# Prologue rework: first-layer scale loads moved earlier, normalised tiles staged through one PSUM bank, first norm and c_act copies rescheduled

A Trainium2 kernel in raw Bass, reviewed for correctness before it was run.

## The reference

~~~python
import jax, jax.numpy as jnp
from jax import lax
import numpy as np
D_MODEL = 1024
BATCH = 1
SEQ = 512
DEPTH = 2
MIX_WIDTH = D_MODEL
CONV_WIDTH = MIX_WIDTH // 2
CONV_GROUPS = 8
CONV_K = 3
RET_HEADS = 4
RET_WIDTH = MIX_WIDTH - CONV_WIDTH
RET_HEAD_DIM = RET_WIDTH // RET_HEADS
CHUNK = 128
D_FF = 4 * D_MODEL
ROPE_BASE = 10000.0
EPS = 1e-6
N_MOD = 6
IN_SIZES = (CONV_WIDTH, CONV_WIDTH, CONV_WIDTH, RET_WIDTH, RET_WIDTH, RET_WIDTH, RET_WIDTH)
IN_COLS = sum(IN_SIZES)
IN_SPLITS = [int(s) for s in np.cumsum(IN_SIZES)[:-1]]
kernel_name = "hybrid_shortconv_retention_adaln_trunk"
def rms_norm(x, g):
    xf = x.astype(jnp.float32)
    y = xf * lax.rsqrt(jnp.mean(xf * xf, axis=-1, keepdims=True) + EPS)
    return (y * g.astype(jnp.float32)).astype(x.dtype)
def rope_tables(t, d):
    inv_freq = ROPE_BASE ** (-jnp.arange(0, d, 2, dtype=jnp.float32) / d)
    ang = jnp.arange(t, dtype=jnp.float32)[:, None] * inv_freq[None, :]
    return jnp.cos(ang), jnp.sin(ang)
def apply_rope(u, cos, sin):
    half = u.shape[-1] // 2
    u1, u2 = u[..., :half], u[..., half:]
    cs, sn = cos[None, :, None, :], sin[None, :, None, :]
    return jnp.concatenate([u1 * cs - u2 * sn, u1 * sn + u2 * cs], axis=-1)
def short_conv(u, w):
    return lax.conv_general_dilated(
        u, w[:, None, :].astype(u.dtype), window_strides=(1,),
        padding=[(CONV_K - 1, 0)], dimension_numbers=('NWC', 'WIO', 'NWC'),
        feature_group_count=u.shape[-1])
def retention_chunkwise(q, k, v):
    b, t, h, d = q.shape
    n = t // CHUNK
    log_g = jnp.log1p(-jnp.exp2(-5.0 - jnp.arange(h, dtype=jnp.float32)))
    idx = jnp.arange(CHUNK, dtype=jnp.float32)
    diff = idx[:, None] - idx[None, :]
    causal = diff >= 0
    inner_decay = jnp.where(causal[None],
                            jnp.exp(log_g[:, None, None] * jnp.where(causal, diff, 0.0)[None]),
                            0.0)
    xi = jnp.exp(log_g[:, None] * (idx + 1.0)[None])
    zeta = jnp.exp(log_g[:, None] * (CHUNK - 1.0 - idx)[None])
    chunk_decay = jnp.exp(log_g * CHUNK)
    qc = q.reshape(b, n, CHUNK, h, d)
    kc = k.reshape(b, n, CHUNK, h, d)
    vc = v.reshape(b, n, CHUNK, h, d)
    scores = jnp.einsum('bnihd,bnjhd->bnhij', qc, kc) * inner_decay[None, None]
    inner = jnp.einsum('bnhij,bnjhe->bnihe', scores, vc)
    kv = jnp.einsum('bnjhd,bnjhe,hj->nbhde', kc, vc, zeta)
    def step(state, kv_n):
        return state * chunk_decay[None, :, None, None] + kv_n, state
    _, states = lax.scan(step, jnp.zeros((b, h, d, d), jnp.float32), kv)
    cross = jnp.einsum('bnihd,nbhde,hi->bnihe', qc, states, xi)
    return (inner + cross).reshape(b, t, h, d)
def setup_inputs(seed: int = 0) -> dict:
    key = jax.random.key(seed)
    ks = jax.random.split(key, 14)
    f32 = jnp.float32
    x = jax.random.normal(ks[0], (BATCH, SEQ, D_MODEL), f32)
    c = jax.random.normal(ks[1], (BATCH, D_MODEL), f32)
    norm1_g = 1.0 + 0.05 * jax.random.normal(ks[2], (DEPTH, D_MODEL), f32)
    w_in = jax.random.normal(ks[3], (DEPTH, D_MODEL, IN_COLS), f32) * D_MODEL ** -0.5
    conv_w = jax.random.normal(ks[4], (DEPTH, CONV_K, CONV_WIDTH), f32) * CONV_K ** -0.5
    ret_norm_g = 1.0 + 0.05 * jax.random.normal(ks[5], (DEPTH, RET_WIDTH), f32)
    w_out = jax.random.normal(ks[6], (DEPTH, MIX_WIDTH, D_MODEL), f32) * MIX_WIDTH ** -0.5
    norm2_g = 1.0 + 0.05 * jax.random.normal(ks[7], (DEPTH, D_MODEL), f32)
    w_up = jax.random.normal(ks[8], (DEPTH, D_MODEL, D_FF), f32) * D_MODEL ** -0.5
    w_down = jax.random.normal(ks[9], (DEPTH, D_FF, D_MODEL), f32) * D_FF ** -0.5
    w_ada = jax.random.normal(ks[10], (DEPTH, D_MODEL, N_MOD * D_MODEL), f32) * (0.5 * D_MODEL ** -0.5)
    b_ada = 0.02 * jax.random.normal(ks[11], (DEPTH, N_MOD * D_MODEL), f32)
    final_g = 1.0 + 0.05 * jax.random.normal(ks[12], (D_MODEL,), f32)
    return {"x": x, "c": c, "norm1_g": norm1_g, "w_in": w_in, "conv_w": conv_w,
            "ret_norm_g": ret_norm_g, "w_out": w_out, "norm2_g": norm2_g,
            "w_up": w_up, "w_down": w_down, "w_ada": w_ada, "b_ada": b_ada,
            "final_g": final_g}
def reference(x, c, norm1_g, w_in, conv_w, ret_norm_g, w_out, norm2_g,
              w_up, w_down, w_ada, b_ada, final_g):
    b, t, _ = x.shape
    cos, sin = rope_tables(t, RET_HEAD_DIM)
    c_act = jax.nn.silu(c)
    for l in range(DEPTH):
        mod = (c_act @ w_ada[l] + b_ada[l])[:, None, :]
        sh1, sc1, g1, sh2, sc2, g2 = jnp.split(mod, N_MOD, axis=-1)
        h = rms_norm(x, norm1_g[l]) * (1.0 + sc1) + sh1
        proj = h @ w_in[l]
        cb, cc, cu, q, k, v, gr = jnp.split(proj, IN_SPLITS, axis=-1)
        y_conv = cb * short_conv(cc * cu, conv_w[l])
        qh = apply_rope(q.astype(jnp.float32).reshape(b, t, RET_HEADS, RET_HEAD_DIM), cos, sin)
        kh = apply_rope(k.astype(jnp.float32).reshape(b, t, RET_HEADS, RET_HEAD_DIM), cos, sin)
        kh = kh * (RET_HEAD_DIM ** -0.5)
        vh = v.astype(jnp.float32).reshape(b, t, RET_HEADS, RET_HEAD_DIM)
        o = retention_chunkwise(qh, kh, vh)
        mu = jnp.mean(o, axis=-1, keepdims=True)
        var = jnp.mean(jnp.square(o - mu), axis=-1, keepdims=True)
        o = ((o - mu) * lax.rsqrt(var + EPS)).reshape(b, t, RET_WIDTH)
        o = (o * ret_norm_g[l].astype(jnp.float32)).astype(x.dtype)
        y_ret = jax.nn.silu(gr) * o
        mix = jnp.concatenate([y_conv, y_ret], axis=-1) @ w_out[l]
        x = x + g1 * mix
        h2 = rms_norm(x, norm2_g[l]) * (1.0 + sc2) + sh2
        x = x + g2 * (jnp.square(jax.nn.relu(h2 @ w_up[l])) @ w_down[l])
    return rms_norm(x, final_g)
_drawn_inputs = setup_inputs
def setup_inputs(seed=0):
    import zlib
    import numpy as np
    out = dict(_drawn_inputs(seed))
    spreads = {}
    factors = {'ret_norm_g': 5.365}
    for name, (base, spread) in spreads.items():
        noise = np.random.default_rng([zlib.crc32(name.encode()), seed]).standard_normal(out[name].shape)
        drawn = base * np.exp(spread * noise) if base else spread * noise
        out[name] = __import__('jax').numpy.asarray(drawn.astype(out[name].dtype))
    for name, factor in factors.items():
        out[name] = (out[name] * factor).astype(out[name].dtype)
    return out
~~~

## The kernel before

This version passed the check below.

Parts that the change does not touch are left out, as marked.

~~~python
from contextlib import ExitStack
import concourse.bass as bass
from concourse import mybir
P = 128
D = 1024
T = 512
DEPTH = 2
KT = D // P
HEADS = 4
EPS = 1e-6
SLOTS = 4
UNITS = 100
STEPS = UNITS // SLOTS
MODS = 6 * KT
TOKEN_TILES = T // P
HALVES = (slice(0, T // 2), slice(T // 2, T))
WHOLE = slice(0, T)
HALVES_D = (slice(0, D // 2), slice(D // 2, D))
SQ_MIX, SQ_MLP = 4 + 2 * 4, 6 + 2 * 2
SQ = SQ_MIX + SQ_MLP
FIRST_MODS = 2 * KT
HALF_TILES = 16
U_V, U_QK, U_HEAD, U_OUT = 0, 4, 12, 28
U_UP = (36, 68)
U_DOWN = (52, 84)
EA_QK, EA_HEAD, EA_UP = 0, 8, (16, 32)
EA = 48
ED_HEAD, ED_OUT, ED_DOWN = 0, 8, (20, 28)
ED = 38
XS_H, XS_Y, XS_H2, XS_U = 0, 16, 24, (40, 56)
XS = 72
C_G1, C_G2, C_CONV, C_RET = 0, 8, 16, 28
PARAMS = 32
M_GATE1, M_SH2, M_SC2, M_GATE2 = range(2 * KT, MODS, KT)
F32 = mybir.dt.float32
F32R = mybir.dt.float32r
ALU = mybir.AluOpType
ACT = mybir.ActivationFunctionType
AX_X = mybir.AxisListType.X
def trunk(nc, xT, c_cols, weights, ada, params, bias, final_g, identity, tables, outT):
    with ExitStack() as ctx:
        def sb(name, shape, dt=F32):
            return ctx.enter_context(nc.sbuf_tensor(name, shape, dt))
        def sem(name):
            return ctx.enter_context(nc.semaphore(name))
        arena_at = -(-nc.sbuf_base // 32) * 32
        arena = sb("arena", [P, 16, D])
        over = [arena_at]
        def view(name, shape, dt=F32):
            size = 4
# ... lines 51 to 97 left out
        sc_sum = sb("sc_sum", [P, KT])
        sc_bias = sb("sc_bias", [P, KT])
        warm = sb("warm", [P, 1])
        gm = sb("gm", [P, 2, KT])
        eps = sb("eps", [P, 1])
        vsum = sb("vsum", [P, HEADS])
        ones = sb("ones", [P, P])
        mean_d = sb("mean_d", [P, 1])
        mean_e = sb("mean_e", [P, P], F32R)
        buf_a = sb("buf_a", [P, 2, T])
        buf_b = sb("buf_b", [P, 2, T])
        ring = [buf_a[:, 0, :], buf_a[:, 1, :], buf_b[:, 0, :], buf_b[:, 1, :]]
        ssum = sb("ssum", [P, T])
        std = sb("std", [P, TOKEN_TILES])
        rstd = sb("rstd", [P, TOKEN_TILES])
        z = sb("z", [P, T + 2])
        ps = ctx.enter_context(nc.psum_tensor("ps", [P, 8, T], F32))
        S_BANK = (4, 5, 6, 6)
        S_COL = (0, 0, 0, 256)
        S_AT = (0, 512, 896, 1152)
        STAT, RMS, O = 4, 5, 7
        OUT_BANK = ((6, 7, 0, 1), (2, 3, 6, 7))
        QK_BANK = (6, 7, 2, 3)
        DOWN_BANK = ((2, 3), (6, 7))
        rinv = ps[:, RMS, :]
        c_row = ps[:, 6:8, :].rearrange("p a t -> p (a t)")
        squared = [ps[:, i, :] for i in range(4)]
        c_in, par_in, rope_in, decay_in = sem("c_in"), sem("par_in"), sem("rope_in"), sem("decay_in")
        x_in = [sem(f"x_in{i}") for i in range(2)]
        sh_in = [sem(f"sh_in{i}") for i in range(KT)]
        sc_in = [sem(f"sc_in{i}") for i in range(KT)]
        w_in = [sem(f"w_in{i}") for i in range(SLOTS)]
        ada_in = [sem(f"ada_in{i}") for i in range(SLOTS)]
        consts = sem("consts")
        c_exp, c_step, c_ps, c_ready = sem("c_exp"), sem("c_step"), sem("c_ps"), sem("c_ready")
        w_hi_done = sem("w_hi_done")
        w_lo_done = sem("w_lo_done")
        pe_half = sem("pe_half")
        pe_unit = sem("pe_unit")
        ada_done = sem("ada_done")
        x_squared, x_added = sem("x_squared"), sem("x_added")
        sh_product, sh_summed, sh_ready = sem("sh_product"), sem("sh_summed"), sem("sh_ready")
        sc_summed = sem("sc_summed")
        mod_added = sem("mod_added")
        evac_act = sem("evac_act")
        evac_dve = sem("evac_dve")
        xs_hi, xs_lo = sem("xs_hi"), sem("xs_lo")
        sq_ready = sem("sq_ready")
        ssum_added = sem("ssum_added")
        ssum_clear = sem("ssum_clear")
        stat_ps, norm_std, norm_r, rinv_ps = sem("stat_ps"), sem("norm_std"), sem("norm_r"), sem("rinv_ps")
        gm_ready = sem("gm_ready")
        xr_ready = sem("xr_ready")
        rope_step = sem("rope_step")
        rope_done = sem("rope_done")
# ... lines 153 to 162 left out
        out_ready, out_done = sem("out_ready"), sem("out_done")
        block = ctx.enter_context(nc.Block())
        def below(value, limit, size=1):
            return nc.s_assert_within(value, 0, limit - size,
                                      skip_runtime_bounds_check_because="under If(l < DEPTH - 1) or If(h < HEADS - 1)")
        @block.sync
        def _(sp):
            def load_weight(l, step, j):
                u = l * UNITS + step * SLOTS + (SLOTS + j)
                sp.wait_ge(w_lo_done, u + 1)
                sp.dma_start(w_raw[:, j, :], weights[bass.ds(below(u, DEPTH * UNITS), 1), :, :].rearrange("a p n -> p (a n)")
                             ).then_inc(w_in[j], 16)
            def load_ada(b, slot, since):
                sp.wait_ge(ada_done, b + (SLOTS - since + 1))
                sp.dma_start(ada_raw[:, slot, :],
                             ada[bass.ds(below(b + FIRST_MODS, DEPTH * MODS), 1), :, :].rearrange("a p n -> p (a n)")
                             ).then_inc(ada_in[slot], 16)
            def load_step(l, step, adas, b, since=SLOTS):
                for j in range(SLOTS):
                    load_weight(l, step, j)
                    for a in range(j * adas // SLOTS, (j + 1) * adas // SLOTS):
                        load_ada(b + a, a % since, since)
            sp.dma_start(c_col[:, 0, :], c_cols).then_inc(c_in, 16)
            sp.dma_start(ident[:], identity).then_inc(c_in, 16)
            for i in range(2):
                sp.dma_start(x[:, 4 * i:4 * i + 4, :], xT[4 * i:4 * i + 4, :, :].rearrange("k p t -> p k t")
                             ).then_inc(x_in[i], 16)
            for j in range(SLOTS):
                sp.dma_start(w_raw[:, j, :], weights[j, :, :]).then_inc(w_in[j], 16)
            sp.dma_start(par[:], params).then_inc(par_in, 16)
            sp.dma_start(bia[:], bias).then_inc(par_in, 16)
            sp.dma_start(fin_g[:], final_g).then_inc(par_in, 16)
            for i in range(KT):
                sp.dma_start(arena[:, 2 * i, :], ada[2 * i, :, :]).then_inc(sh_in[i], 16)
                sp.dma_start(arena[:, 2 * i + 1, :], ada[2 * i + 1, :, :]).then_inc(sc_in[i], 16)
            sp.wait_ge(w_lo_done, 2 * SLOTS)
            with sp.Fori(0, DEPTH) as l:
                b0 = l * MODS
                for j in range(SLOTS):
                    load_weight(l, 0, j)
                with sp.If(l < 1):
                    at = slice(HEADS * T, HEADS * T + 2 * T)
                    sp.dma_start(tab[:, at], tables[:, at]).then_inc(rope_in, 16)
                for j in range(SLOTS):
                    load_ada(b0 + j, j, SLOTS)
                with sp.If(l < 1):
                    at = slice(0, HEADS * T)
                    sp.dma_start(tab[:, at], tables[:, at]).then_inc(decay_in, 16)
                load_step(l, 1, 4, b0 + 4)
                load_step(l, 2, 4, b0 + 8)
                with sp.Fori(0, HEADS) as i:
                    load_step(l, i + 3, 2, b0 + i * 2 + 12, since=2)
                for j in range(SLOTS):
                    load_weight(l, 7, j)
                    load_ada(b0 + (20 + j), j, 2 if j < 2 else SLOTS)
                load_step(l, 8, 0, 0)
                with sp.Fori(0, 4) as i:
                    load_step(l, i + 9, 2, b0 + i * 2 + 24, since=2)
                with sp.Fori(0, 8) as i:
                    load_weight(l, i + 13, 0)
                    load_weight(l, i + 13, 1)
                    with sp.If(l < DEPTH - 1):
# ... lines 225 to 232 left out
            for half, at in enumerate(HALVES):
                for k in range(0, KT, 2):
                    sp.wait_ge(out_ready, half * KT + k + 2)
                    sp.dma_start(outT[k:k + 2, :, at].rearrange("k p t -> p k t"), x[:, k:k + 2, at]
                                 ).then_inc(out_done, 16)
            sp.wait_ge(out_done, 16 * KT)
        @block.tensor
        def _(pe):
# ... lines 241 to 246 left out
            def unit(u, j, bank, hi, lo, k0=0, first=True, last=True):
                pe.wait_ge(w_lo_done, u + (SLOTS + 1))
                for k in range(KT):
                    mm = three(bank, j, k, hi[:, k0 + k, :], lo[:, k0 + k, :], first and k == 0, last and k == KT - 1)
                mm.then_inc(pe_unit, 1)
            def unit_half(j, bank, half, hi, lo, k0=0, first=True, last=True):
                for k in range(KT):
                    mm = three(bank, j, k, hi[:, k0 + k, :], lo[:, k0 + k, :], first and k == 0, last and k == KT - 1,
                               HALVES[half])
                if half:
                    mm.then_inc(pe_unit, 1)
                elif last:
                    mm.then_inc(pe_half, 1)
            def mean_squares(n, half, added, tiles=2):
                pe.wait_ge(ssum_added, added + 2)
                for t in range(half * 2, half * 2 + tiles):
                    mm = nc.tensor.matmul(ps[:, STAT, t:t + 1], ssum[:, t * P:(t + 1) * P], mean_d[:],
                                          start=True, stop=True, skip_group_check=True)
                mm.then_inc(stat_ps, 1)
            def spread(n, half, at):
                pe.wait_ge(norm_r, n * 4 + half * 2)
                nc.tensor.matmul(ps[:, RMS, at], ones[:], ssum[:, at], start=True, stop=True).then_inc(rinv_ps, 1)
            def v_tile(k, t, units, start, last):
                a, b = units
# ... lines 271 to 275 left out
                return nc.tensor.matmul(out, hl, wh, start=False, stop=last, skip_group_check=True)
            def v_end(k0, tiles, xs=None):
                for units in ((0, 2), (2, 4)):
                    for k in range(k0, KT):
                        if xs is not None and units[0] == 0:
                            pe.wait_ge(xs_lo, xs + (k + 1))
                        for t in tiles:
                            mm = v_tile(k, t, units, False, k == KT - 1)
                            if k == KT - 1 and t < 3 and units[0]:
                                mm.then_inc(v_ready, 1)
                    mm.then_inc(pe_unit, 2)
            def v_step(u, xs, n, added):
                for units in ((0, 2), (2, 4)):
                    for j in range(*units):
                        pe.wait_ge(w_lo_done, u + (j + SLOTS + 1))
                    for part in ([0, 1],) if units[0] == 0 else ([0], [1]):
                        for k in range(KT):
                            if units[0] == 0:
                                pe.wait_ge(xs_lo, xs + (k + 1))
                            for t in part:
                                mm = v_tile(k, t, units, units[0] == 0 and k == 0, k == KT - 1)
                        if units[0]:
                            mm.then_inc(v_ready, 1)
                        if part == [0, 1]:
                            mean_squares(n, 1, added)
# ... lines 301 to 303 left out
                for k in range(4):
                    pe.wait_ge(xs_lo, xs + (KT + k + 1))
                    for t in (2, 3):
                        v_tile(k, t, (0, SLOTS), k == 0, False)
                v_end(4, (2, 3), xs + KT)
            def first_step(u, xs, n, added):
                def product(half, j, k):
                    return three(j, j, k, h_hi[:, k, :], h_lo[:, k, :], half == 0 and k == 0, k == KT - 1, HALVES[half])
                for j in range(2):
                    pe.wait_ge(w_lo_done, u + (j + SLOTS + 1))
                    for k in range(4):
                        if j == 0:
                            pe.wait_ge(xs_lo, xs + (k + 1))
                        product(0, j, k)
                for k in range(4, KT):
                    pe.wait_ge(xs_lo, xs + (k + 1))
                    for j in range(2):
                        product(0, j, k)
# ... lines 322 to 358 left out
            with pe.Fori(0, DEPTH) as l:
# ... lines 360 to 366 left out
                with pe.Fori(0, HEADS) as h:
# ... lines 368 to 397 left out
                    nc.tensor.matmul(ps[:, STAT, :], mean_e[:], osq_hi[:], start=True, stop=False)
                    nc.tensor.matmul(ps[:, STAT, :], mean_e[:], osq_lo[:], start=False, stop=True).then_inc(var_ps, 1)
                    pe.wait_ge(evac_dve, ed + h * 2 + 2)
                    unit(uh + 3, 3, 3, h_hi, h_lo)
                for k0, k1 in ((0, 6), (6, KT)):
                    for j in range(SLOTS):
                        if k0 == 0:
                            pe.wait_ge(w_lo_done, u0 + (U_OUT + j + SLOTS + 1))
                        for k in range(k0, k1):
                            if j == 0:
                                pe.wait_ge(xs_lo, xs + (XS_Y + k + 1))
                            mm = three(j, j, k, y_hi[:, k, :], y_lo[:, k, :], k == 0, k == KT - 1)
                        if k0:
                            mm.then_inc(pe_unit, 1)
                n, added = l * 2 + 1, l * SQ
                for half in range(2):
# ... lines 414 to 423 left out
                for half in range(2):
# ... lines 425 to 432 left out
                    with pe.Fori(0, 4 - half) as i:
                        for m in range(2):
                            pe.wait_ge(evac_act, ea + (EA_UP[half] + 15 + m))
                            pe.wait_ge(evac_dve, ed + i * 2 + (ED_DOWN[half] + m + 1))
                            for kk in range(2):
                                pe.wait_ge(xs_lo, xs + (XS_U[half] + 8 * (kk + 1)))
                                unit(u0 + i * SLOTS + (U_DOWN[half] + 2 * m + kk), 2 * m + kk, 2 + m, u_hi, u_lo,
                                     k0=8 * kk, first=(kk == 0), last=(kk == 1))
# ... lines 441 to 460 left out
        def _(act):
            def split_hi(l, step, j):
                u = l * UNITS + step * SLOTS + (SLOTS + j)
                act.wait_ge(w_in[j], (l * STEPS + step) * 16 + 32)
                act.wait_ge(pe_unit, u + 1)
                nc.scalar.copy(w_hi[:, j, :], w_raw[:, j, :]).then_inc(w_hi_done, 1)
            def pe_has(l, u):
                act.wait_ge(pe_unit, l * UNITS + u + (SLOTS + 1))
# ... lines 469 to 473 left out
            def norm_root(n, half, tiles=2):
                act.wait_ge(stat_ps, n * 2 + half)
                t = slice(half * 2, half * 2 + 2) if tiles == 2 else slice(0, tiles)
                nc.scalar.activation(std[:, t], ps[:, STAT, t], ACT.Sqrt, bias=eps[:, 0:1]).then_inc(norm_std, 1)
            def high(n, which, half, k):
                shift = 2 * k if which == 0 else M_SH2 + k
                act.wait_ge(xr_ready, n * 16 + (half * KT + k - 7))
                nc.scalar.activation(h_hi[:, k, HALVES[half]], ring[k % 4][:, HALVES[half]], ACT.Identity,
                                     bias=mod[:, shift:shift + 1]).then_inc(xs_hi, 1)
            def square(added, s, xk, at=WHOLE):
                act.wait_ge(ssum_added, added + s + 1)
# ... lines 485 to 490 left out
                norm_root(n, 0)
                split_hi(l, step, 0)
                split_hi(l, step, 1)
                tiles(0, 1)
                squares(1)
                tiles(2, 3)
                squares(2)
                tiles(4)
                split_hi(l, step, 2)
                tiles(5, 6)
                squares(3)
                tiles(7)
                split_hi(l, step, 3)
                norm_root(n, 1)
                for k in range(KT):
                    high(n, which, 1, k)
            act.sem_inc(std_ready, 1)
            act.wait_ge(c_in, 32)
            nc.scalar.activation(c_col[:, 1, :], c_col[:, 0, :], ACT.Exp, scale=-1.0).then_inc(c_exp, 1)
            act.wait_ge(consts, 1)
            nc.scalar.activation(warm[:], eps[:], ACT.Sqrt)
            nc.scalar.activation(mean_e[:], ones[:], ACT.Copy, scale=1.0 / P).then_inc(mean_ready, 1)
            for m in range(KT):
                act.wait_ge(x_in[m // 4], 16)
                if m >= 4:
                    act.wait_ge(x_added, max(m - 4, 1))
                nc.scalar.activation(squared[m % 4] if m else ssum[:], x[:, m, :], ACT.Square).then_inc(x_squared, 1)
                if m in (4, 6):
                    i = m // 2 - 2
                    act.wait_ge(c_ps, i + 1)
                    nc.scalar.copy(c_act[:, HALVES_D[i]], ps[:, 6 + i, :]).then_inc(c_ready, 1)
            def first_split(j):
                act.wait_ge(w_in[j], 16)
                nc.scalar.copy(w_hi[:, j, :], w_raw[:, j, :]).then_inc(w_hi_done, 1)
            def first_shift(k):
                act.wait_ge(sh_product, k + 1)
                nc.scalar.activation(arena[:, 2 * k, :], arena[:, 2 * k, :], ACT.Identity,
                                     accum_out=sh_sum[:, k:k + 1]).then_inc(sh_summed, 1)
                act.wait_ge(sh_summed, k + 1)
                nc.scalar.activation(mod[:, 2 * k:2 * k + 1], sh_sum[:, k:k + 1], ACT.Identity,
                                     bias=bia[:, 2 * k:2 * k + 1]).then_inc(sh_ready, 1)
            def first_high(k):
                act.wait_ge(xr_ready, k + 1)
                act.wait_ge(sh_ready, k + 1)
                nc.scalar.activation(h_hi[:, k, :], ring[k % 4], ACT.Identity, bias=mod[:, 2 * k:2 * k + 1]
                                     ).then_inc(xs_hi, 2)
            first_split(0)
            first_split(1)
            norm_root(0, 1, TOKEN_TILES)
            first_split(2)
            first_split(3)
            act.wait_ge(par_in, 48)
            for k in range(KT):
                first_shift(k)
                first_high(k)
            with act.Fori(0, DEPTH) as l:
                for j in range(SLOTS):
                    split_hi(l, 0, j)
                for i in range(2):
                    for j in range(SLOTS):
                        bank = QK_BANK[j]
                        pe_has(l, i * 4 + (U_QK + j))
                        act.wait_ge(rope_done, l * 8 + i * 4 + (j + 1))
                        nc.scalar.copy(buf_b[0:64, j % 2, :], ps[64:128, bank, :])
                        nc.scalar.copy(buf_b[64:128, j % 2, :], ps[0:64, bank, :])
                        nc.scalar.copy(buf_a[:, j % 2, :], ps[:, bank, :]).then_inc(evac_act, 1)
                        split_hi(l, i + 1, j)
                        if i == 1 and j == 1:
                            qk_high(l, 0)
                with act.Fori(0, HEADS) as h:
                    n = l * HEADS + h
                    pe_has(l, h * 4 + U_HEAD)
                    nc.scalar.activation(egr[:], ps[:, 0, :], ACT.Exp, scale=-1.0)
                    nc.scalar.copy(gr[:], ps[:, 0, :]).then_inc(evac_act, 1)
                    split_hi(l, h + 3, 0)
                    pe_has(l, h * 4 + (U_HEAD + 1))
                    nc.scalar.copy(cc, ps[:, 1, :]).then_inc(evac_act, 1)
                    split_hi(l, h + 3, 1)
                    act.wait_ge(rope_done, l * 8 + 10)
                    act.wait_ge(o_ps, n + 2)
                    nc.scalar.activation(buf_a[:, 0, :], ps[:, O, :], ACT.Square).then_inc(osq_ready, 1)
                    act.wait_ge(osq_ready, n + 1)
                    nc.scalar.copy(osq_hi[:], buf_a[:, 0, :]).then_inc(osq_hi_done, 1)
                    split_hi(l, h + 3, 2)
                    act.wait_ge(var_ps, n + 1)
                    nc.scalar.activation(buf_a[:, 1, :], ps[:, STAT, :], ACT.Sqrt, bias=eps[:, 0:1]).then_inc(std_ready, 1)
                    with act.If(h < HEADS - 1):
                        qk_high(l, below(h + 1, HEADS))
                    act.wait_ge(evac_dve, l * ED + h * 2 + (ED_HEAD + 4))
                    nc.scalar.copy(y_hi[:, bass.ds(h * 2, 1), :].rearrange("p a t -> p (a t)"), conv).then_inc(xs_hi, 1)
                    act.wait_ge(gate_step, n * 3 + 3)
                    nc.scalar.copy(y_hi[:, bass.ds(h * 2 + 1, 1), :].rearrange("p a t -> p (a t)"), buf_b[:, 1, :]
# ... lines 583 to 630 left out
        def _(dve):
# ... lines 632 to 644 left out
            def add_bias(pair, col):
                dve.wait_ge(ada_done, pair * 2 + (SLOTS + 2))
                nc.vector.tensor_tensor(mod[:, bass.ds(col, 2)], ada_sum[:],
                                        bia[:, bass.ds(below(pair * 2 + FIRST_MODS, DEPTH * MODS, 2), 2)],
                                        ALU.add).then_inc(mod_added, 1)
            def early_ada(l, b):
                pair = l * (MODS // 2) + b // 2
# ... lines 652 to 661 left out
            def xs_low(l, i, out, full, hi):
                dve.wait_ge(xs_hi, l * XS + i + 1)
                nc.vector.tensor_tensor(out, full, hi.bitcast(F32), ALU.subtract).then_inc(xs_lo, 1)
            def norm_scale(n, half, tiles=2):
                t0 = half * 2 if tiles == 2 else 0
                dve.wait_ge(norm_std, n * 2 + half)
                nc.vector.reciprocal(rstd[:, t0:t0 + tiles], std[:, t0:t0 + tiles]).then_inc(norm_r, 1)
                dve.wait_ge(norm_r, n * 4 + (half * 2 - 1))
                nc.vector.tensor_tensor(ssum[:, t0 * P:(t0 + tiles) * P].rearrange("p (a b) -> p a b", b=P),
                                        ident[:].unsqueeze(1).to_broadcast([P, tiles, P]),
                                        rstd[:, t0:t0 + tiles].unsqueeze(2).to_broadcast([P, tiles, P]), ALU.mult
                                        ).then_inc(norm_r, 1)
            def norm_gain(n, which, scale, g):
                nc.vector.scalar_tensor_tensor(out=gm[:, which, :], in0=scale, scalar=1.0, in1=g,
                                               op0=ALU.add, op1=ALU.mult).then_inc(gm_ready, 1)
            def product(xs, n, which, half, k):
                if k == 0:
                    dve.wait_ge(gm_ready, n + (KT - 1) + 1)
                    dve.wait_ge(rinv_ps, n * 2 + half)
                if k >= 4:
                    dve.wait_ge(xs_lo, xs + (half * KT + k - 3))
                at = HALVES[half]
                nc.vector.scalar_tensor_tensor(out=ring[k % 4][:, at], in0=x[:, k, at], scalar=gm[:, which, k:k + 1],
                                               in1=rinv[:, at], op0=ALU.mult, op1=ALU.mult).then_inc(xr_ready, 1)
            def low(xs, which, half, k):
                shift = 2 * k if which == 0 else M_SH2 + k
                at = HALVES[half]
                dve.wait_ge(xs_hi, xs + (half * KT + k + 1))
                nc.vector.scalar_tensor_tensor(out=h_lo[:, k, at], in0=ring[k % 4][:, at],
                                               scalar=mod[:, shift:shift + 1], in1=h_hi[:, k, at].bitcast(F32),
                                               op0=ALU.add, op1=ALU.subtract).then_inc(xs_lo, 1)
            def between(l, step, xs, n, which, rest):
                def tiles(half, *ks):
# ... lines 695 to 714 left out
            def final(half):
                at = HALVES[half]
                dve.wait_ge(rinv_ps, 4 * DEPTH + half)
                for k in range(KT):
                    nc.vector.scalar_tensor_tensor(out=x[:, k, at], in0=x[:, k, at], scalar=fin_g[:, k:k + 1],
                                                   in1=rinv[:, at], op0=ALU.mult, op1=ALU.mult).then_inc(out_ready, 1)
            def qk_low(l, h):
                dve.wait_ge(qk_hi_done, l * HEADS + h + 1)
# ... lines 723 to 726 left out
            def center_v(l, i, t):
                if t < 3:
                    dve.wait_ge(v_ready, l * 3 + (t + 1))
                else:
                    pe_has(l, U_V + 3)
                dve.wait_ge(v_centered, l * TOKEN_TILES + (i + 1))
                vp = ps[:, t, :].rearrange("p (h e) -> p h e", e=P)
                nc.vector.tensor_reduce(vsum[:], vp, AX_X, ALU.add).then_inc(v_summed, 1)
                dve.wait_ge(v_summed, l * TOKEN_TILES + (i + 1))
                nc.vector.scalar_tensor_tensor(
                    out=v_tok[:, :, t * P:(t + 1) * P], in0=vsum[:].unsqueeze(2).to_broadcast([P, HEADS, P]),
                    scalar=-1.0 / P, in1=vp, op0=ALU.mult, op1=ALU.add).then_inc(v_centered, 1)
            def residual(m, bank, gate_col, at=WHOLE):
                xm = x[:, bass.ds(m, 1), at].rearrange("p a t -> p (a t)")
                nc.vector.scalar_tensor_tensor(out=xm, in0=ps[:, bank, at], scalar=mod[:, bass.ds(m + gate_col, 1)],
                                               in1=xm, op0=ALU.mult, op1=ALU.add).then_inc(evac_dve, 1)
            dve.sem_inc(w_lo_done, SLOTS)
            dve.sem_inc(ada_done, SLOTS)
            dve.sem_inc(evac_dve, 2)
            dve.sem_inc(mod_added, KT)
            for s in (v_centered, o_read, conv_step):
                dve.sem_inc(s, 1)
            nc.vector.memset(eps[:], EPS)
            nc.vector.memset(z[:], 0.0)
            nc.vector.memset(mean_d[:], 1.0 / D)
            nc.vector.memset(ones[:], 1.0).then_inc(consts, 1)
            dve.wait_ge(c_exp, 1)
            nc.vector.tensor_scalar(c_col[:, 1, :], c_col[:, 1, :], 1.0, None, ALU.add).then_inc(c_step, 1)
            dve.wait_ge(c_step, 1)
            nc.vector.reciprocal(c_col[:, 1, :], c_col[:, 1, :]).then_inc(c_step, 1)
            dve.wait_ge(c_step, 2)
            nc.vector.tensor_tensor(c_col[:, 1, :], c_col[:, 0, :], c_col[:, 1, :], ALU.mult).then_inc(c_step, 1)
            dve.wait_ge(c_step, 3)
            for i in range(2):
                at = slice(i * TOKEN_TILES, (i + 1) * TOKEN_TILES)
                nc.vector.tensor_tensor(ada_raw[:, 0, HALVES_D[i]].rearrange("p (a b) -> p a b", b=P),
                                        ident[:].unsqueeze(1).to_broadcast([P, KT // 2, P]),
                                        c_col[:, 1, at].unsqueeze(2).to_broadcast([P, KT // 2, P]), ALU.mult
                                        ).then_inc(c_step, 1)
            for m in range(1, KT):
                dve.wait_ge(x_squared, m + 1)
                if m > 1:
                    dve.wait_ge(x_added, m - 1)
                nc.vector.tensor_tensor(ssum[:], ssum[:], squared[m % 4], ALU.add
                                        ).then_inc(x_added, 1)
            dve.wait_ge(par_in, 48)
            nc.vector.tensor_scalar(sc_bias[:], bia[:, 1:2 * KT:2], 1.0, None, ALU.add).then_inc(sc_summed, 1)
            dve.wait_ge(c_ready, 2)
            def first_scale(k):
                dve.wait_ge(sc_in[k], 16)
                nc.vector.tensor_tensor_reduce(out=arena[:, 2 * k + 1, :], in0=arena[:, 2 * k + 1, :], in1=c_row,
                                               scale=1.0, scalar=0.0, op0=ALU.mult, op1=ALU.add,
                                               accum_out=sc_sum[:, k:k + 1]).then_inc(sc_summed, 1)
            def first_gain(k):
                dve.wait_ge(sc_summed, k + 2)
                nc.vector.scalar_tensor_tensor(out=gm[:, 0, k:k + 1], in0=sc_sum[:, k:k + 1], scalar=sc_bias[:, k:k + 1],
                                               in1=par[:, C_G1 + k:C_G1 + k + 1], op0=ALU.add, op1=ALU.mult
                                               ).then_inc(gm_ready, 1)
            def first_product(k):
                if k == 0:
                    dve.wait_ge(rinv_ps, 1)
                if k >= 4:
                    dve.wait_ge(xs_lo, 2 * k - 6)
                dve.wait_ge(gm_ready, k + 1)
                nc.vector.scalar_tensor_tensor(out=ring[k % 4], in0=x[:, k, :], scalar=gm[:, 0, k:k + 1],
                                               in1=rinv, op0=ALU.mult, op1=ALU.mult).then_inc(xr_ready, 1)
            def first_low(k):
                dve.wait_ge(xs_hi, 2 * k + 2)
                nc.vector.scalar_tensor_tensor(out=h_lo[:, k, :], in0=ring[k % 4], scalar=mod[:, 2 * k:2 * k + 1],
                                               in1=h_hi[:, k, :].bitcast(F32), op0=ALU.add, op1=ALU.subtract
                                               ).then_inc(xs_lo, 2)
            def first_split(j):
                dve.wait_ge(w_hi_done, j + 1)
                nc.vector.tensor_tensor(w_lo[:, j, :], w_raw[:, j, :], w_hi[:, j, :].bitcast(F32), ALU.subtract
                                        ).then_inc(w_lo_done, 1)
            first_split(0)
            norm_scale(0, 1, TOKEN_TILES)
            first_scale(0)
            first_gain(0)
            first_split(3)
            first_scale(1)
            first_gain(1)
            for k in range(KT):
                first_product(k)
                if k + 2 < KT:
                    first_scale(k + 2)
                    first_gain(k + 2)
                first_low(k)
            with dve.Fori(0, DEPTH) as l:
                split_lo(l, 0, 0)
                split_lo(l, 0, 1)
                for i in range(2):
                    center_v(l, i, 2 + i)
                    split_lo(l, 0, 2 + i)
                center_v(l, 2, 0)
                center_v(l, 3, 1)
                for j in range(SLOTS):
                    early_ada(l, j)
                for j in range(SLOTS):
                    split_lo(l, 1, j)
                    early_ada(l, 4 + j)
                for j in range(SLOTS):
                    split_lo(l, 2, j)
                    if j == 2:
                        qk_low(l, 0)
                    early_ada(l, 8 + j)
                dve.wait_ge(decay_in, 16)
                with dve.Fori(0, HEADS) as h:
                    n = l * HEADS + h
# ... lines 836 to 852 left out
                    dve.wait_ge(conv_step, n * 3 + 1)
                    nc.vector.tensor_tensor(z[:, 2:T + 2], ps[:, 2, :], cc, ALU.mult).then_inc(evac_dve, 1)
                    split_lo(l, h + 3, 2)
                    tap = [par[:, bass.ds(l * PARAMS + h * 3 + (C_CONV + t), 1)] for t in range(3)]
                    dve.wait_ge(evac_dve, l * ED + h * 2 + (2 + ED_HEAD + 1))
                    dve.wait_ge(xs_lo, l * XS + h * 2 + XS_Y)
                    nc.vector.tensor_scalar(conv, z[:, 0:T], tap[0], None, ALU.mult).then_inc(conv_step, 1)
                    for t in (1, 2):
                        dve.wait_ge(conv_step, n * 3 + (t + 1))
                        nc.vector.scalar_tensor_tensor(out=conv, in0=z[:, t:t + T], scalar=tap[t], in1=conv,
                                                       op0=ALU.mult, op1=ALU.add).then_inc(conv_step, 1)
                    dve.wait_ge(var_ps, n + 1)
                    nc.vector.scalar_tensor_tensor(out=buf_b[:, 1, :], in0=ps[:, O, :],
                                                   scalar=par[:, bass.ds(l * PARAMS + h + C_RET, 1)], in1=gr[:],
                                                   op0=ALU.mult, op1=ALU.mult).then_inc(o_read, 1)
                    dve.wait_ge(std_ready, n + 2)
                    nc.vector.scalar_tensor_tensor(out=egr[:], in0=egr[:], scalar=1.0, in1=buf_a[:, 1, :],
                                                   op0=ALU.add, op1=ALU.mult).then_inc(gate_step, 1)
                    with dve.If(h < HEADS - 1):
                        qk_low(l, below(h + 1, HEADS))
                    dve.wait_ge(gate_step, n * 3 + 1)
                    nc.vector.reciprocal(buf_b[:, 0, :], egr[:]).then_inc(gate_step, 1)
                    pe_has(l, h * 4 + (U_HEAD + 3))
                    dve.wait_ge(conv_step, n * 3 + 4)
                    nc.vector.tensor_tensor(conv, ps[:, 3, :], conv, ALU.mult).then_inc(evac_dve, 1)
                    dve.wait_ge(gate_step, n * 3 + 2)
                    nc.vector.tensor_tensor(buf_b[:, 1, :], buf_b[:, 1, :], buf_b[:, 0, :], ALU.mult
# ... lines 880 to 1067 left out
def kernel(x, c, norm1_g, w_in, conv_w, ret_norm_g, w_out, norm2_g, w_up, w_down, w_ada, b_ada, final_g):
# ... lines 1069 to 1091 left out
    aps = {k: nc.dram_tensor(k, v.shape, mybir.dt.from_np(v.dtype), kind="ExternalInput").ap()
           for k, v in arrays.items()}
    outT = nc.dram_tensor("outT", (KT, P, T), F32, kind="ExternalOutput").ap()
# ... lines 1095 to 1098 left out
~~~

## The change

The change shortens the path to the first matmuls. Parameters and the first two scale blocks are loaded ahead of the weights, ScalarE finishes all its squares before copying `c_act`, and VectorE starts the first scale reduction as soon as the broadcast `c` row is in PSUM. The normalised product of each first-layer tile goes into a free PSUM bank (`xr`, bank `STAT`) instead of the four-slot SBUF ring, which puts the ScalarE read nearer its source. The first gain and the diagonal of reciprocal roots are rewritten as `tensor_scalar` operations.

~~~diff
--- before.py
+++ after.py
@@ -19,8 +19,9 @@
 SQ_MIX, SQ_MLP = 4 + 2 * 4, 6 + 2 * 2
 SQ = SQ_MIX + SQ_MLP
 FIRST_MODS = 2 * KT
 HALF_TILES = 16
+SCALES_FIRST = 2
 U_V, U_QK, U_HEAD, U_OUT = 0, 4, 12, 28
 U_UP = (36, 68)
 U_DOWN = (52, 84)
 EA_QK, EA_HEAD, EA_UP = 0, 8, (16, 32)
@@ -121,8 +122,9 @@
         DOWN_BANK = ((2, 3), (6, 7))
         rinv = ps[:, RMS, :]
         c_row = ps[:, 6:8, :].rearrange("p a t -> p (a t)")
         squared = [ps[:, i, :] for i in range(4)]
+        xr = ps[:, STAT, :]
         c_in, par_in, rope_in, decay_in = sem("c_in"), sem("par_in"), sem("rope_in"), sem("decay_in")
         x_in = [sem(f"x_in{i}") for i in range(2)]
         sh_in = [sem(f"sh_in{i}") for i in range(KT)]
         sc_in = [sem(f"sc_in{i}") for i in range(KT)]
@@ -186,16 +188,21 @@
             sp.dma_start(ident[:], identity).then_inc(c_in, 16)
             for i in range(2):
                 sp.dma_start(x[:, 4 * i:4 * i + 4, :], xT[4 * i:4 * i + 4, :, :].rearrange("k p t -> p k t")
                              ).then_inc(x_in[i], 16)
+            def load_scale(k):
+                sp.dma_start(arena[:, 2 * k + 1, :], ada[2 * k + 1, :, :]).then_inc(sc_in[k], 16)
+            sp.dma_start(par[:], params).then_inc(par_in, 16)
+            sp.dma_start(bia[:], bias).then_inc(par_in, 16)
+            for k in range(SCALES_FIRST):
+                load_scale(k)
             for j in range(SLOTS):
                 sp.dma_start(w_raw[:, j, :], weights[j, :, :]).then_inc(w_in[j], 16)
-            sp.dma_start(par[:], params).then_inc(par_in, 16)
-            sp.dma_start(bia[:], bias).then_inc(par_in, 16)
             sp.dma_start(fin_g[:], final_g).then_inc(par_in, 16)
-            for i in range(KT):
-                sp.dma_start(arena[:, 2 * i, :], ada[2 * i, :, :]).then_inc(sh_in[i], 16)
-                sp.dma_start(arena[:, 2 * i + 1, :], ada[2 * i + 1, :, :]).then_inc(sc_in[i], 16)
+            for k in range(KT):
+                sp.dma_start(arena[:, 2 * k, :], ada[2 * k, :, :]).then_inc(sh_in[k], 16)
+                if k + SCALES_FIRST < KT:
+                    load_scale(k + SCALES_FIRST)
             sp.wait_ge(w_lo_done, 2 * SLOTS)
             with sp.Fori(0, DEPTH) as l:
                 b0 = l * MODS
                 for j in range(SLOTS):
@@ -514,12 +521,11 @@
                 act.wait_ge(x_in[m // 4], 16)
                 if m >= 4:
                     act.wait_ge(x_added, max(m - 4, 1))
                 nc.scalar.activation(squared[m % 4] if m else ssum[:], x[:, m, :], ACT.Square).then_inc(x_squared, 1)
-                if m in (4, 6):
-                    i = m // 2 - 2
-                    act.wait_ge(c_ps, i + 1)
-                    nc.scalar.copy(c_act[:, HALVES_D[i]], ps[:, 6 + i, :]).then_inc(c_ready, 1)
+            for i in range(2):
+                act.wait_ge(c_ps, i + 1)
+                nc.scalar.copy(c_act[:, HALVES_D[i]], ps[:, 6 + i, :]).then_inc(c_ready, 1)
             def first_split(j):
                 act.wait_ge(w_in[j], 16)
                 nc.scalar.copy(w_hi[:, j, :], w_raw[:, j, :]).then_inc(w_hi_done, 1)
             def first_shift(k):
@@ -531,15 +537,14 @@
                                      bias=bia[:, 2 * k:2 * k + 1]).then_inc(sh_ready, 1)
             def first_high(k):
                 act.wait_ge(xr_ready, k + 1)
                 act.wait_ge(sh_ready, k + 1)
-                nc.scalar.activation(h_hi[:, k, :], ring[k % 4], ACT.Identity, bias=mod[:, 2 * k:2 * k + 1]
+                nc.scalar.activation(h_hi[:, k, :], xr, ACT.Identity, bias=mod[:, 2 * k:2 * k + 1]
                                      ).then_inc(xs_hi, 2)
             first_split(0)
-            first_split(1)
             norm_root(0, 1, TOKEN_TILES)
-            first_split(2)
-            first_split(3)
+            for j in (1, 2, 3):
+                first_split(j)
             act.wait_ge(par_in, 48)
             for k in range(KT):
                 first_shift(k)
                 first_high(k)
@@ -768,45 +773,49 @@
                 if m > 1:
                     dve.wait_ge(x_added, m - 1)
                 nc.vector.tensor_tensor(ssum[:], ssum[:], squared[m % 4], ALU.add
                                         ).then_inc(x_added, 1)
-            dve.wait_ge(par_in, 48)
-            nc.vector.tensor_scalar(sc_bias[:], bia[:, 1:2 * KT:2], 1.0, None, ALU.add).then_inc(sc_summed, 1)
-            dve.wait_ge(c_ready, 2)
             def first_scale(k):
                 dve.wait_ge(sc_in[k], 16)
                 nc.vector.tensor_tensor_reduce(out=arena[:, 2 * k + 1, :], in0=arena[:, 2 * k + 1, :], in1=c_row,
                                                scale=1.0, scalar=0.0, op0=ALU.mult, op1=ALU.add,
                                                accum_out=sc_sum[:, k:k + 1]).then_inc(sc_summed, 1)
             def first_gain(k):
                 dve.wait_ge(sc_summed, k + 2)
-                nc.vector.scalar_tensor_tensor(out=gm[:, 0, k:k + 1], in0=sc_sum[:, k:k + 1], scalar=sc_bias[:, k:k + 1],
-                                               in1=par[:, C_G1 + k:C_G1 + k + 1], op0=ALU.add, op1=ALU.mult
-                                               ).then_inc(gm_ready, 1)
+                nc.vector.tensor_scalar(gm[:, 0, k:k + 1], sc_sum[:, k:k + 1], sc_bias[:, k:k + 1],
+                                        par[:, C_G1 + k:C_G1 + k + 1], ALU.add, ALU.mult).then_inc(gm_ready, 1)
             def first_product(k):
                 if k == 0:
                     dve.wait_ge(rinv_ps, 1)
-                if k >= 4:
-                    dve.wait_ge(xs_lo, 2 * k - 6)
                 dve.wait_ge(gm_ready, k + 1)
-                nc.vector.scalar_tensor_tensor(out=ring[k % 4], in0=x[:, k, :], scalar=gm[:, 0, k:k + 1],
+                nc.vector.scalar_tensor_tensor(out=xr, in0=x[:, k, :], scalar=gm[:, 0, k:k + 1],
                                                in1=rinv, op0=ALU.mult, op1=ALU.mult).then_inc(xr_ready, 1)
             def first_low(k):
                 dve.wait_ge(xs_hi, 2 * k + 2)
-                nc.vector.scalar_tensor_tensor(out=h_lo[:, k, :], in0=ring[k % 4], scalar=mod[:, 2 * k:2 * k + 1],
+                nc.vector.scalar_tensor_tensor(out=h_lo[:, k, :], in0=xr, scalar=mod[:, 2 * k:2 * k + 1],
                                                in1=h_hi[:, k, :].bitcast(F32), op0=ALU.add, op1=ALU.subtract
                                                ).then_inc(xs_lo, 2)
             def first_split(j):
                 dve.wait_ge(w_hi_done, j + 1)
                 nc.vector.tensor_tensor(w_lo[:, j, :], w_raw[:, j, :], w_hi[:, j, :].bitcast(F32), ALU.subtract
                                         ).then_inc(w_lo_done, 1)
+            def first_norm():
+                dve.wait_ge(norm_std, 1)
+                nc.vector.reciprocal(rstd[:], std[:]).then_inc(norm_r, 1)
+                dve.wait_ge(norm_r, 1)
+                for t in range(TOKEN_TILES):
+                    mm = nc.vector.tensor_scalar(ssum[:, t * P:(t + 1) * P], ident[:], rstd[:, t:t + 1], None, ALU.mult)
+                mm.then_inc(norm_r, 1)
+            dve.wait_ge(c_ps, 2)
+            first_scale(0)
+            dve.wait_ge(par_in, 48)
+            nc.vector.tensor_scalar(sc_bias[:], bia[:, 1:2 * KT:2], 1.0, None, ALU.add).then_inc(sc_summed, 1)
+            first_norm()
+            first_scale(1)
+            first_gain(0)
+            first_gain(1)
             first_split(0)
-            norm_scale(0, 1, TOKEN_TILES)
-            first_scale(0)
-            first_gain(0)
             first_split(3)
-            first_scale(1)
-            first_gain(1)
             for k in range(KT):
                 first_product(k)
                 if k + 2 < KT:
                     first_scale(k + 2)
~~~

## The check

The check is the build for the chip, then a run in the instruction-level simulator with its race detector on. The run must end, and the outputs must be finite and agree with the reference within bounds. The ways it can end:

A. it passes
B. a data race: two accesses to the same memory (SBUF, PSUM or DRAM) that nothing orders, a PSUM bank conflict among them
C. a semaphore race: a wait that different increments can meet, or an increment or clear that is not ordered with a wait and can change what the wait sees
D. deadlock or hang: instructions wait on each other for ever, whether the build finds the cycle, the simulator stops, or the run times out
E. NaN or inf turns up in an output or on the way
F. wrong values: finite, but they differ from the reference by more than the check allows
G. a read of memory that was never written or still holds another tile's data, or an access out of bounds
H. the build refuses the kernel: no space, an operand or instruction that the hardware rules do not allow, or a check of the builder such as low-precision accumulation
I. the chip stops the program with an error

## The review, before the run

**`xr`, bank 4 (least trusted).** The four-slot ring becomes one slot.
- Writer: `first_product(k)` on VectorE. Readers: `first_high(k)` on ScalarE and `first_low(k)` on VectorE.
- Write to ScalarE read: ordered by `act.wait_ge(xr_ready, k + 1)`.
- ScalarE read to next write: `first_low(k)` waits `xs_hi, 2 * k + 2`, and product k+1 follows it in VectorE's stream. Safe.
- VectorE read to next VectorE write: the stream is `product(k-1), scale(k+1), gain(k+1), low(k-1), product(k)`. The only wait in `product(k)` for k ≥ 1 is `gm_ready, k + 1`, which `gain(k)` met earlier, before `low(k-1)`. Nothing waits for `low(k-1)` to complete, which would be `xs_lo >= 2*k`.
- The old code waited `xs_lo, 2 * k - 6`, exactly the completion of `low(k-4)` for a ring of four. The change deletes that wait while cutting the reuse distance from four to one.

The rest of the kernel guards this same hazard on the same engine:
- `center_v` waits `v_centered` only to protect `vsum`.
- The `z` write waits `conv_step, n * 3 + 1`.
- `product` waits `xs_lo` for k ≥ 4.
- Two of these semaphores carry a seed increment so that the first trip passes.

That pattern suggests the detector does not take program order on one engine as completion. If so, `product(1)` against `low(0)` is the first report. If it exempts an in-order read followed by a write, this place is harmless.

**`c_row`, banks 6 and 7.** The old `dve.wait_ge(c_ready, 2)` put VectorE's reads after both ScalarE copies into `c_act`. VectorE now waits only `c_ps, 2`, and ScalarE's copies have moved behind its last square.
- After square 7, ScalarE copies banks 6 and 7. VectorE does one add and then runs `first_scale(0)` over both banks, so the two can overlap with nothing between them.
- The Trainium skill's PSUM page says that a ScalarE read and a VectorE read of one bank and quadrant collide. Two reads are not a byte-level race, so this counts only if the tool checks banks.

**Semaphore counts.**
- `sc_summed`: `scale(0)` gives 1, `sc_bias` 2, `scale(1)` 3. `gain(0)` waits 2 and `gain(1)` waits 3; later `scale(k)` brings it to k+2. The swapped order is safe.
- `norm_r`: the reciprocal gives 1 and the last of four multiplies gives 2. `spread` for n = 0 over all tokens needs 2, and `norm_scale(1, 0)` still sees 3. Safe.
- `xr_ready` and `gm_ready` end at 8, `xs_hi` and `xs_lo` at 16, all unchanged.
- `par_in` is still three DMAs and is waited only at 48. `sc_in` and `sh_in` stay one per block.

**Deadlock.** VectorE's `first_norm` needs ScalarE's `norm_root`, which needs `first_split(0)`, PE's statistics and the finished adds. None of these needs a later VectorE step. ScalarE's splits 1 to 3 come before VectorE's `first_split(3)` wait. No cycle found.

**Other buffers.**
- `ssum` is overwritten by `first_norm` only after `norm_std`, which follows PE's read through `stat_ps`.
- Bank 4's statistics are read before `xr` overwrites them, through `norm_std`, `norm_r` and `rinv_ps`.
- PE's visible later uses of banks 4 to 7 follow the first `xs_lo` consumers.
- `ada_raw` slot 0 is reloaded only after `w_lo_done` reaches 8, which follows VectorE's `c_ps` wait.

**Operands and numerics.**
- `first_product` reads one PSUM tensor (`rinv`) and one SBUF tensor; `first_low` likewise. All PSUM writes are fp32.
- The gain's two pointer scalars are both fp32, and `(sum + bias) * g` is the same formula as before.
- The diagonal multiply gives the same values. `xr` is fully written before it is read.

Chances: A 0.37, B 0.55, C 0.02, D 0.02, E 0.01, F 0.01, G 0.01, H 0.01, I 0.00.
Forecast: B.

## The result

The version failed with a data race.

~~~text
PsumBankConflict: PSUM bank conflict (core 0): DVE READ(ps) and the earlier Activation READ(ps) both use PSUM bank 6, partitions 0-31, and nothing orders them: the earlier instruction is Activation instruction #12 and engine DVE is only synchronized with Activation instructions through #11. Two engines may not access one 2048-byte PSUM bank within the same 32-partition quadrant at the same time, reads included and whether or not their bytes overlap (here partitions 0-127 on Activation and 0-127 on DVE): the bank is one single-ported RAM per partition and the hardware does not arbitrate. On trn2 the NEFF runs to completion and NRT reports TRAINIUM_NC_ERROR_TYPE_PSUM_COLLISION (NRT_EXEC_COMPLETED_WITH_ERR, code 1004), a colliding read can return corrupted data and a colliding Activation or DVE write is mostly dropped; measured for every pairing of a PE write, an Activation read or write and a DVE read or write in one block, clean across quadrants and across banks. Order the two with a semaphore wait, or put them on different banks. (neuron-cc's scheduler fences such pairs, in a pass concourse does not run; Tile serializes the accesses to each PSUM bank.)
Prior Instruction I-3001 : ACT TensorCopy wait:S[c_ps]>=1 out=[dt.float32@c_act_set:[[1024, 128], [1, 512]]] in=[dt.float32@ps_set+3072:[[4096, 128], [1, 512]]]  update:S[c_ready]++1
Current Instruction I-4131 : DVE TENSOR_TENSOR_REDUCE wait:S[sc_in0]>=16 out=[dt.float32@arena_set+1024:[[16384, 128], [1, 1024]], dt.float32@sc_sum_set:[[8, 128], [1, 1]]] in=[dt.float32@arena_set+1024:[[16384, 128], [1, 1024]], dt.float32@ps_set+3072:[[4096, 128], [1, 1024]], 0, 1] isa_opcode=174 verify=True op_name=TENSOR_TENSOR_REDUCE rd1_en=True subdim=0 shape=CustomDveShape.TTSS imm2=0.0 row=1 perf_max=0 stateful=False 
~~~

## The repair

A later version passed the same check. Against the failing version:

~~~diff
--- before.py
+++ after.py
@@ -780,18 +780,20 @@
                                                scale=1.0, scalar=0.0, op0=ALU.mult, op1=ALU.add,
                                                accum_out=sc_sum[:, k:k + 1]).then_inc(sc_summed, 1)
             def first_gain(k):
                 dve.wait_ge(sc_summed, k + 2)
                 nc.vector.tensor_scalar(gm[:, 0, k:k + 1], sc_sum[:, k:k + 1], sc_bias[:, k:k + 1],
                                         par[:, C_G1 + k:C_G1 + k + 1], ALU.add, ALU.mult).then_inc(gm_ready, 1)
             def first_product(k):
                 if k == 0:
                     dve.wait_ge(rinv_ps, 1)
+                else:
+                    dve.wait_ge(xs_lo, 2 * k)
                 dve.wait_ge(gm_ready, k + 1)
                 nc.vector.scalar_tensor_tensor(out=xr, in0=x[:, k, :], scalar=gm[:, 0, k:k + 1],
                                                in1=rinv, op0=ALU.mult, op1=ALU.mult).then_inc(xr_ready, 1)
             def first_low(k):
                 dve.wait_ge(xs_hi, 2 * k + 2)
                 nc.vector.scalar_tensor_tensor(out=h_lo[:, k, :], in0=xr, scalar=mod[:, 2 * k:2 * k + 1],
                                                in1=h_hi[:, k, :].bitcast(F32), op0=ALU.add, op1=ALU.subtract
                                                ).then_inc(xs_lo, 2)
             def first_split(j):
@@ -799,19 +801,19 @@
                 nc.vector.tensor_tensor(w_lo[:, j, :], w_raw[:, j, :], w_hi[:, j, :].bitcast(F32), ALU.subtract
                                         ).then_inc(w_lo_done, 1)
             def first_norm():
                 dve.wait_ge(norm_std, 1)
                 nc.vector.reciprocal(rstd[:], std[:]).then_inc(norm_r, 1)
                 dve.wait_ge(norm_r, 1)
                 for t in range(TOKEN_TILES):
                     mm = nc.vector.tensor_scalar(ssum[:, t * P:(t + 1) * P], ident[:], rstd[:, t:t + 1], None, ALU.mult)
                 mm.then_inc(norm_r, 1)
-            dve.wait_ge(c_ps, 2)
+            dve.wait_ge(c_ready, 2)
             first_scale(0)
             dve.wait_ge(par_in, 48)
             nc.vector.tensor_scalar(sc_bias[:], bia[:, 1:2 * KT:2], 1.0, None, ALU.add).then_inc(sc_summed, 1)
             first_norm()
             first_scale(1)
             first_gain(0)
             first_gain(1)
             first_split(0)
             first_split(3)
~~~

## Which parts matter

Each of these was run through the same check:

- only the part of the repair at lines 789 to 789 (from `dve.wait_ge(gm_ready, k + 1)`) of the failing version: failed with a data race, as before
- only the part of the repair at lines 808 to 808 (from `dve.wait_ge(c_ps, 2)`) of the failing version: failed with a data race ("RaceCondition: Single-core race (core 0) / WRITE(ps) without proper synchronization with prior op READ(ps) which is DVE instruction #35, but this WRITE is only synchronized with DVE instructions through #33. / Prior Instruction I-4159 : DVE TensorScalarPtr out=[dt.float32r@h_lo_set:[[4096, 128], [1, 512]]] in=[dt.float32@ps_set+2048:[[4096, 128], [1, 512]], dt.float32@mod_set:[[48, 128], [1, 1]], dt.float32@h_hi_set:[[4096, 128], [1, 512]]] op0=AluOpType.add reverse0=False op1=AluOpType.subtract reverse1=False apply_transpose=False is_tensor_scalar_addr=")

## Why

**The reported fault.** `c_row` is `ps[:, 6:8, :]`, so it covers banks 6 and 7. Two engines read it in the prologue. ScalarE copies it to `c_act` with `nc.scalar.copy(c_act[:, HALVES_D[i]], ps[:, 6 + i, :])`. VectorE reads the same columns as `in1=c_row` in `first_scale`.

The change replaced `dve.wait_ge(c_ready, 2)` with `dve.wait_ge(c_ps, 2)`. The first semaphore says that ScalarE has finished both copies; the second says only that the matmuls have filled the banks. ScalarE's copies wait for `c_ps` as well, so the same event releases both readers and neither waits for the other.

The change also moved the copies behind all eight squares. The message can be counted out from the printed ScalarE code:
- The `Exp` is #1, the `warm` activation #2 and the `mean_e` activation #3.
- The squares for m = 0 to 7 are #4 to #11.
- The copy for i = 0 is #12.

VectorE's last add waits `x_squared` at 8, which is the square #11. Nothing later on VectorE before `first_scale(0)` waits for ScalarE, hence "only synchronized with Activation instructions through #11". The operands agree. Both read from `ps_set+3072`, and 3072 = 6 × 512 is the start of bank 6. VectorE's 1024 elements run on into bank 7, where the copy for i = 1 is unordered too.

With the old placement, both copies came before square 7. The tool's "through" wording suggests that the `x_squared` wait would then have covered them. Dropping `c_ready` under the old placement was not run.

**A second fault behind it.** With only the `c_ready` line restored, the check reports a race on `xr`. The printed prior instruction reads `ps_set+2048`, which is bank 4, and takes column 0 of `mod`, so it is `first_low(0)`. The text does not print the conflicting write. The next write to `xr` in VectorE's order is `first_product(1)`.

That product's only wait is `gm_ready, k + 1`, which an earlier gain meets. The old `xs_lo, 2 * k - 6` guarded a ring of four slots, and it was deleted when the ring became a single slot. The detector does not count VectorE's program order as completion.

**The repair.** `dve.wait_ge(c_ready, 2)` removes the bank conflict by placing VectorE's reads after both copies. It loses nothing from the `c_ps` wait, because ScalarE waits `c_ps` at 1 and 2 before those copies.

`dve.wait_ge(xs_lo, 2 * k)` for k ≥ 1 removes the second race. Each `first_low` adds 2, so 2k is the completion of `first_low(k - 1)`, which stands earlier in VectorE's stream.

The part runs show that both lines are needed. With the `xs_lo` line alone the check fails as before; with the `c_ready` line alone it fails on `xr`. Both lines add a real ordering and suppress nothing.

The reordered loads, `first_norm`, the `tensor_scalar` gain and the later ScalarE copies all stay in the passing version. None of them fails this check while these waits stand.

The runs do not settle what the added waits cost in time.

## On a chip

The bank conflict can do harm on a chip when the two engines read the same bank at the same time: the Trainium skill's PSUM page reports that ScalarE and VectorE reads of one bank and quadrant raised `PSUM_COLLISION` (status 1004) on every measured execute and mostly returned wrong data, so `c_act` or the scale sums could be corrupted. Whether they overlap in a given run depends on timing that is not shown, for instance when `sc_in0` arrives. For the second race, a VectorE write after its own read of `xr`, nothing shown measures harm on a chip.

## The review in hindsight

The letter was right, but the review ranked the reported fault second. It traced the `c_row` overlap correctly, then set it aside: "Two reads are not a byte-level race, so this counts only if the tool checks banks." That doubt was left open although the wording of case B lists a PSUM bank conflict, and the PSUM page the review cites says that reads against reads collide.

Its claim that "`product(1)` against `low(0)` is the first report" also skipped program order. `first_scale(0)` stands well before the loop over `first_product`, so its conflict is met first. The printed VectorE stream shows that.

The `xr` analysis was sound. The old wait was matched to a ring of four, the new distance was found to be one, and the missing value `xs_lo >= 2*k` is the wait that the repair adds. The run with only `c_ready` restored confirms that race.

## What to carry to other kernels

When a consumer's wait is moved from "the other reader is done" to "the data is ready", list every engine that reads the same PSUM banks. Two engines reading one bank and quadrant need an order between them even though neither writes. When a ring of buffers shrinks, recompute the reuse wait for the new distance rather than deleting it; the detector reported a write after a read on one engine when no semaphore ordered the two. One report can hide another, so check the remaining suspects after the first is fixed.
